# Two-layer network: attention with pooling, cross-attention, feed-forward, and gated delta rule

A Trainium2 kernel in Tile, and a series of changes to it. Each change is traced through the code, then its result is given.

The hidden state stays in SBUF as eight `[P, S]` slices of one tile, and the `proj` methods work on operands split into high and low parts and sum three matmuls per `k` in PSUM. The even layer runs four head pairs through `attend` with a softmax over masked scores, beside four pooling groups. The odd layer runs a gated delta rule over four chunks: it builds decays in `E`, forms `Bh`, inverts 32-row triangular blocks on the vector engine through DRAM staging in `da` and `db`, and scans over `Dv`. Independent projections are generators in a first-in, first-out queue, and `self.fill(amount)` emits at least that many units of them, or all that are left, between the dependent steps. The framework orders each reader behind the writers emitted before it, so the order in which the generators emit decides what a reader sees.

## The inputs

The reference program's inputs, by name, type and shape:

~~~text
x: float32 [1, 512, 1024]
mem: float32 [1, 256, 1024]
mem_norm: float32 [1024]
norm_mix: float32 [2, 1024]
norm_xattn: float32 [2, 1024]
norm_ffn: float32 [2, 1024]
ev_w_in: float32 [1, 1024, 2048]
pool_w: float32 [1, 4, 128, 128]
pool_scale: float32 [1, 512]
ev_w_out: float32 [1, 1024, 1024]
od_w_in: float32 [1, 1024, 3080]
sgu_ln_g: float32 [1, 512]
sgu_ln_b: float32 [1, 512]
sgu_w: float32 [1, 4, 128, 128]
sgu_b: float32 [1, 4, 128]
dn_conv: float32 [1, 4, 1536]
dn_a_log: float32 [1, 4]
dn_dt_bias: float32 [1, 4]
dn_norm_g: float32 [1, 128]
od_w_out: float32 [1, 1024, 1024]
xattn_wq: float32 [2, 1024, 1024]
xattn_wkv: float32 [2, 1024, 2048]
xattn_wo: float32 [2, 1024, 1024]
ffn_w_up: float32 [2, 1024, 5632]
ffn_conv: float32 [2, 3, 5632]
ffn_w_down: float32 [2, 2816, 1024]
final_norm: float32 [1024]
~~~

## The kernel

This version passes the check below. Parts that the changes do not touch are left out, as marked.

~~~python
from collections import deque
from contextlib import ExitStack
import concourse.bass as bass
import concourse.tile as tile
from concourse import mybir
F32 = mybir.dt.float32
F32R = mybir.dt.float32r
I32 = mybir.dt.int32
BF16 = mybir.dt.bfloat16
AF = mybir.ActivationFunctionType
ALU = mybir.AluOpType
AX = mybir.AxisListType.X
PSUM = bass.MemoryType.PSUM
P = 128
S = 512
D = 1024
KT = D // P
TT = S // P
M = 256
EPS = 1e-6
DFF = 2816
FT = DFF // P
SPLIT = 5
PB = 2
WB = 3, 3, 2
KB = 2
FILL_QT = 7
FILL_AV = 6
FILL_INV = 2.7
FILL_LEV = 1.5
FILL_SCAN = 2
THIRDS = ((0, 8), (8, 15), (15, 22))
POOL_WINDOWS = (2, 4, 8, 16)
def f32(ap):
    return ap.bitcast(F32)
class Kernel:
    def __init__(self, ctx, tc, ins, out, dumps=None):
        self.ctx, self.tc, self.nc = ctx, tc, tc.nc
        self.i, self.out, self.dumps = ins, out, dumps or {}
        pool = lambda name, bufs, **kw: ctx.enter_context(tc.tile_pool(name=name, bufs=bufs, **kw))
# ... lines 41 to 53 left out
    def later(self, *gens):
        self.queue.extend(gens)
    def fill(self, amount):
        while amount > 0 and self.queue:
            done = next(self.queue[0], None)
            if done is None:
                self.queue.popleft()
            else:
                amount -= done
    def finish_gen(self, gen):
        while gen in self.queue:
            self.fill(1)
    def drain(self):
        while self.queue:
            self.fill(1)
    def n(self, s):
        self.uid += 1
        return f"{s}_{self.uid}"
    def mm(self):
        return self.ps_mm.tile([P, 512], F32, tag="mm", name=self.n("mm"))
    def sc(self):
        return self.ps_sc.tile([P, 512], F32, tag="sc", name=self.n("sc"))
    def pt(self):
        return self.ps_pt.tile([P, 512], F32, tag="pt", name=self.n("pt"))
    def tmp(self, shape=(P, S), tag="t", bufs=None, dt=F32, pool=None):
        return (pool or self.wk).tile(list(shape), dt, tag=tag, bufs=bufs, name=self.n(tag))
    def tiny(self, w, tag, bufs=2):
        return self.small.tile([P, w], F32, tag=tag, bufs=bufs, name=self.n(tag))
    def split(self, h, l, src, scale=None, sub=None):
        nc = self.nc
        if scale is None:
            nc.scalar.copy(h, src)
            (sub or nc.vector).tensor_sub(l, src, f32(h))
        else:
            nc.scalar.activation(h, src, AF.Copy, scale=scale)
            nc.vector.scalar_tensor_tensor(l, src, scale, f32(h), op0=ALU.mult, op1=ALU.subtract)
    def mm3(self, ps, lh, ll, rh, rl, start, stop):
        t = self.nc.tensor
        t.matmul(ps, lh, rh, start=start, stop=False)
        t.matmul(ps, lh, rl, start=False, stop=False)
        t.matmul(ps, ll, rh, start=False, stop=stop)
    def fetch(self, src):
        raw = self.wraw.tile([P, 1024], F32, tag="raw", name=self.n("wr"))
        self.nc.sync.dma_start(raw[:, :src.shape[-1]], src)
        return raw
    def wload(self, src, sub=None, raw=None, parts=1):
# ... lines 100 to 102 left out
        h = self.wsp.tile([P, 1024], F32R, tag="wh", name=self.n("wh"))
        l = self.wsp.tile([P, 1024], F32R, tag="wl", bufs=WB[2], name=self.n("wl"))
# ... lines 105 to 122 left out
    def proj(self, src, xs, n=S, sub=None, between={}):
        h, l = self.wload(src, sub)
        ps = self.mm()
        for k, (xh, xl) in enumerate(xs):
            if k in between:
                between[k]()
            c = slice(k * P, (k + 1) * P)
            self.mm3(ps[:, :n], h[:, c], l[:, c], xh, xl, k == 0, k == len(xs) - 1)
        return ps
    def proj_late(self, srcs, xs):
        ws = [(*self.wload(src), self.mm()) for src in srcs]
        K = len(xs)
        for ks in (range(K - 1), range(K - 1, K)):
            for h, l, ps in ws:
                for k in ks:
                    c = slice(k * P, (k + 1) * P)
                    self.mm3(ps, h[:, c], l[:, c], *xs[k], k == 0, k == K - 1)
        return [ps for _, _, ps in ws]
    def proj_gen(self, src, xs, done, n=S, sub=None):
        h, l = self.wload(src, sub)
        ps = self.mm()
        for k, (xh, xl) in enumerate(xs):
            c = slice(k * P, (k + 1) * P)
            self.mm3(ps[:, :n], h[:, c], l[:, c], xh, xl, k == 0, k == len(xs) - 1)
            if k == len(xs) - 1:
                done(ps)
            yield n / S
    def proj_tok_gen(self, srcs, xs, nt, done, sub=None):
        ps = [self.mm() for _ in range(nt)]
        for m, src in enumerate(srcs):
            h, l = self.wload(src, sub)
            for j in range(2):
                k = 2 * m + j
                xh, xl = xs[k]
                c = slice(j * 512, (j + 1) * 512)
                for t in range(nt):
                    q = slice(t * P, t * P + P)
                    self.mm3(ps[t], xh[:, q], xl[:, q], h[:, c], l[:, c], k == 0, k == KT - 1)
                    if k == KT - 1:
                        done(t, ps[t])
                    yield 1
    def proj_tok(self, srcs, xs, nt=TT, sub=None, raws=(), banks=None):
        ps = banks or [self.mm() for _ in range(nt)]
        for m, src in enumerate(srcs):
            h, l = self.wload(src, sub, *((raws[m], 2) if m < len(raws) else ()))
            for j in range(2):
                k = 2 * m + j
                xh, xl = xs[k]
                c = slice(j * 512, (j + 1) * 512)
                for t in range(nt):
                    q = slice(t * P, (t + 1) * P)
                    self.mm3(ps[t], xh[:, q], xl[:, q], h[:, c], l[:, c], k == 0, k == KT - 1)
        return ps
    def rsqrt(self, v, w, tag):
        nc = self.nc
        iv = self.small.tile([P, w], I32, tag="rsq_i", name=self.n("rsqi"))
        r = self.tiny(w, "rsq_r")
        nc.vector.tensor_scalar(iv, v.bitcast(I32), 1, None, op0=ALU.logical_shift_right)
        nc.vector.tensor_scalar(r.bitcast(I32), iv, -1, 0x5F3759DF, op0=ALU.mult, op1=ALU.add)
        for it in range(3):
            a = self.tiny(w, "rsq_a")
            nc.vector.tensor_mul(a, r, r)
            b = self.tiny(w, "rsq_b")
            nc.vector.scalar_tensor_tensor(b, v, -0.5, a, op0=ALU.mult, op1=ALU.mult)
            r2 = self.tiny(w, tag if it == 2 else "rsq_r")
            nc.vector.scalar_tensor_tensor(r2, b, 1.5, r, op0=ALU.add, op1=ALU.mult)
            r = r2
        return r
    def norm_begin(self, gain):
        self.g, self.acc, self.xs = gain, self.tmp(tag="acc", bufs=1), [None] * KT
    def norm_tile(self, k):
        nc = self.nc
        h = self.h[k]
        xh = self.xp.tile([P, S], F32R, tag="xh", name=self.n("xh"))
        xl = self.xp.tile([P, S], F32R, tag="xl", name=self.n("xl"))
        self.split(xh, xl, h, scale=self.g[:, k:k + 1])
        self.xs[k] = (xh, xl)
        self.sumsq(h, slice(0, S), k == 0)
    def sumsq(self, h, q, first):
        nc, acc = self.nc, self.acc[:, q]
        if first:
            nc.scalar.square(acc, h)
        else:
            sq = self.tmp(tag="sq")[:, q]
            nc.scalar.square(sq, h)
            nc.vector.tensor_add(acc, acc, sq)
# ... lines 209 to 219 left out
    def norm_around(self, srcs, xs):
        got = {}
        def sums():
            got["r"] = self.norm_end()
        def row():
            got["rb"] = self.norm_row(got["r"])
        ps = self.proj(srcs[0], xs, between={KT - 1: sums}), self.proj(srcs[1], xs, between={6: row})
        return ps, got["r"], got["rb"]
    def norm_row(self, r):
        return self.row_bc(r, TT, self.tmp(tag="acc", bufs=1))
    def row_ps(self, r, nt):
        pb = self.pt()
        for t in range(nt):
            self.nc.tensor.transpose(pb[:, t * P:(t + 1) * P], r[:, t:t + 1].to_broadcast([P, P]), self.ident)
        return pb
    def row_bc(self, r, nt, out):
        pb = self.row_ps(r, nt)
        self.nc.scalar.copy(out[:, :nt * P], pb[:, :nt * P])
        return out
    def add_h(self, n, ps):
        self.nc.vector.tensor_add(self.h[n], self.h[n], ps)
    def act_tile(self):
        h = self.act.tile([P, S], F32R, tag="ah", name=self.n("ah"))
        l = self.act.tile([P, S], F32R, tag="al", name=self.n("al"))
        return h, l
    def dump(self, name):
        if name in self.dumps:
            for k in range(KT):
                self.nc.sync.dma_start(self.dumps[name][k * P:(k + 1) * P, :], self.h[k])
    def setup(self):
        nc, i, c = self.nc, self.i, self.const
        self.hall = self.hp.tile([P, KT, S], F32, name="h")
        self.h = [self.hall[:, k, :] for k in range(KT)]
        self.gains = c.tile([P, 8, KT], F32, name="gains")
        nc.scalar.dma_start(self.gains, i["gains"])
        self.first = []
        for k in range(KT):
            if k < 6:
                if k % 2 == 0:
                    self.first.append(self.wraw.tile([P, 1024], F32, tag="raw", name=self.n("wr")))
# ... lines 260 to 262 left out
        self.mem_r = c.tile([P, 2], F32, name="mem_r")
# ... lines 264 to 269 left out
        warm = c.tile([P, 1], F32, name="warm")
        nc.gpsimd.memset(warm, 0.0)
        nc.scalar.activation(warm, warm, AF.Exp)
        self.ident_r = c.tile([P, P], F32R, name="ident")
# ... lines 274 to 277 left out
        self.ones2 = c.tile([P, 2], F32, name="ones2")
        nc.gpsimd.memset(self.ones2, 1.0)
        self.pscale = c.tile([P, 4], F32, name="pscale")
        nc.scalar.dma_start(self.pscale, i["pool_scale"])
    def gain(self, j):
        return self.gains[:, j, :]
    def even(self):
        nc, tc, i = self.nc, self.tc, self.i
        with ExitStack() as st:
            self.act = st.enter_context(tc.tile_pool(name="act_e", bufs=KT))
            ep = st.enter_context(tc.tile_pool(name="ep", bufs=2))
            e1 = st.enter_context(tc.tile_pool(name="e1", bufs=1))
            mp = st.enter_context(tc.tile_pool(name="mem0", bufs=1))
            mask = e1.tile([P, S], BF16, name="mask")
# ... lines 292 to 294 left out
            icnt = e1.tile([P, 16], F32, name="icnt")
# ... lines 296 to 302 left out
            W = i["ev_w"]
# ... lines 304 to 308 left out
            ncq = self.tiny(TT, "ncq", 1)
            nc.vector.tensor_scalar(cq, r, 0.125, None, op0=ALU.mult)
            nc.vector.tensor_scalar(ncq, r, -0.125, None, op0=ALU.mult)
            vs = [None] * TT
            for t in (2, 3, 0, 1):
                vv = e1.tile([P, 4, 2, 2, 64], F32R, tag=f"vv{t}", name=f"vv{t}")
                v4 = pv[t].rearrange("p (r h d) -> p r h d", h=2, d=64)
                for hh in range(2):
                    self.split(vv[:, :, hh, hh], vv[:, :, hh, 1 - hh], v4[:, :, hh], scale=r[:, t:t + 1])
                vs[t] = vv
            b_out, poolw, pooled_t = [], {}, {}
            def pooled(g, w, ps):
                pf = self.tmp(tag="kf", bufs=3)
                nc.vector.tensor_mul(pf, ps, rb)
                cur, sh = pf, 1
                while sh < w:
                    nx = self.tmp(tag="sq")
                    nc.vector.tensor_copy(nx[:, :sh], cur[:, :sh])
                    nc.vector.tensor_add(nx[:, sh:], cur[:, sh:], cur[:, :S - sh])
                    cur, sh = nx, 2 * sh
                po = ep.tile([P, S], F32, tag="po", bufs=1, name=self.n("po"))
                nc.vector.scalar_tensor_tensor(po[:, w:], cur[:, w:], 1.0 / w, pf[:, w:], op0=ALU.mult,
                                               op1=ALU.subtract)
                nc.vector.tensor_mul(po[:, :w], cur[:, :w], icnt[:, :w])
                nc.vector.tensor_sub(po[:, :w], po[:, :w], pf[:, :w])
                pooled_t[g] = po
                poolw[g] = ep.tile([P, P], F32, tag="poolw", bufs=1, name=self.n("poolw"))
                nc.scalar.dma_start(poolw[g], i["pool_w"][:, g, :])
            def pool_tail(g):
                y = self.mm()
                nc.tensor.matmul(y, poolw[g], pooled_t[g], start=True, stop=True)
                bh, bl = self.act_tile()
                self.split(bh, bl, y, scale=self.pscale[:, g:g + 1])
                b_out.append((bh, bl))
                yield 1
            def pool_gen(g):
                return self.proj_gen(W[8 + g], xs, lambda ps: pooled(g, POOL_WINDOWS[g], ps))
            kq = {n: [None] * 4 for n in range(4)}
            def keys(pr, ps):
                kf = self.tmp(tag="kf", bufs=3)
                nc.vector.tensor_mul(kf, ps, rb)
                kh, kl = (ep.tile([P, S], F32R, tag=t, bufs=KB, name=self.n(t)) for t in ("kh", "kl"))
                self.split(kh, kl, kf)
                kq[pr][:2] = kh, kl
            def queries(pr, ps):
                qh, ql = (ep.tile([P, S], F32R, tag=t, bufs=KB, name=self.n(t)) for t in ("qh", "ql"))
                self.split(qh, ql, ps)
                kq[pr][2:] = qh, ql
            def kq_gens(pr):
                return [self.proj_gen(W[4 + pr], xs, lambda ps: keys(pr, ps)),
                        self.proj_gen(W[pr], xs, lambda ps: queries(pr, ps))]
            a_out = []
            def attend(pr):
# ... lines 362 to 365 left out
                pts = [(ep.tile([P, 3, S], F32R, tag="pth", bufs=PB, name=self.n("pth")),
                        ep.tile([P, 3, S], F32R, tag="ptl", bufs=PB, name=self.n("ptl"))) for _ in range(2)]
                def scores(qt):
                    nk = (qt + 1) * P
                    q = slice(qt * P, qt * P + P)
                    ss = [self.sc() for _ in range(2)]
                    for n, (x, y) in enumerate(((qh, kh), (qh, kl), (ql, kh))):
                        for s, w in zip(ss, rows):
                            nc.tensor.matmul(s[:, :nk], x[w, q], y[w, :nk], start=n == 0, stop=n == 2)
                    ps_ = []
                    for s in ss:
                        mx = self.tiny(1, "mx", 4)
                        nc.vector.tensor_tensor_reduce(out=s[:, :nk], in0=s[:, :nk], in1=mask[:, S - nk:], scale=1.0,
                                                       scalar=-3e38, op0=ALU.add, op1=ALU.max, accum_out=mx)
                        nb = self.tiny(1, "nb", 4)
                        nc.vector.tensor_scalar(nb, mx, ncq[:, qt:qt + 1], None, op0=ALU.mult)
                        p = self.tmp(tag="p", bufs=2, pool=ep)
                        sm = self.tiny(1, "sm", 4)
                        nc.scalar.activation(p[:, :nk], s[:, :nk], AF.Exp, bias=nb, scale=cq[:, qt:qt + 1],
                                             accum_out=sm)
                        rs = self.tiny(1, "rs", 4)
                        nc.vector.reciprocal(rs, sm)
                        nc.scalar.activation(p[:, :nk], p[:, :nk], AF.Copy, scale=rs)
                        ps_.append(p)
                    return ps_
                def turn(qt, ps_):
                    q = slice(qt * P, qt * P + P)
                    for p, (pth, ptl) in zip(ps_, pts):
                        t_ = self.pt()
                        for kt in range(qt + 1):
                            nc.tensor.transpose(t_[:, kt * P:(kt + 1) * P], p[:, kt * P:(kt + 1) * P], self.ident)
                        n = min(qt + 1, 3)
                        self.split(pth[:, :n, q], ptl[:, :n, q],
                                   t_[:, :n * P].rearrange("p (k q) -> p k q", q=P))
                        if qt == 3:
                            self.split(pth[:, 1, :P], ptl[:, 1, :P], t_[:, 3 * P:])
                for qt in range(TT):
                    ps_ = scores(qt)
                    self.fill(FILL_QT + (4 if (pr, qt) == (0, 3) else 0))
                    turn(qt, ps_)
                yield
                af = self.tmp(tag="kf", bufs=3)
                for hh, (w, (pth, ptl)) in enumerate(zip(rows, pts)):
                    o = self.mm()
                    for kt in range(TT):
                        a, b = (kt, slice(kt * P, S)) if kt < 3 else (1, slice(0, P))
                        v = vs[kt][:, pr, hh].rearrange("p j d -> p (j d)")
                        for j, pt in enumerate((pth, ptl)):
                            nc.tensor.matmul(o[:, kt * P:], v, pt[:, a, b], start=kt + j == 0, stop=kt + j == TT)
                    nc.scalar.copy(af[w], o[rows[1 - hh]])
                    nc.vector.tensor_add(af[w], af[w], o[w])
                self.split(ah, al, af)
                yield
            keys(0, first[0])
            queries(0, first[1])
            rms = self.mem_rms()
            parts = self.mem_split(
                lambda k: (mp.tile([P, S], F32R, name=f"mh{k}"), mp.tile([P, S], F32R, name=f"ml{k}")))
            def step(gen):
                yield next(gen)
            def mem_part(kind, n):
                if not hasattr(self, "mem_gen"):
                    self.mem_gen = dict(zip("kv", self.mem_gens(0)))
                yield from self.mem_gen[kind][n]
            def mixed(gen, small, at):
                for n, u in enumerate(gen):
                    yield u
                    if n in at:
                        next(small)
            mk_ = [mem_part("k", n) for n in range(KT)]
            plan = [[step(rms)] + kq_gens(1)[1:] + [mixed(pool_gen(0), parts, (1, 4, 7)), mixed(mem_part("v", 0), parts, (2, 6))],
                    [pool_tail(0), pool_gen(1), mem_part("v", 1)], [pool_tail(1), pool_gen(2), *mk_[:4]],
                    [pool_tail(2), pool_gen(3), *mk_[4:], pool_tail(3)]]
            next(rms)
            self.later(kq_gens(1)[0])
            self.fill(6)
            for pr in range(4):
                need = kq_gens(pr + 1) if 0 < pr < 3 else plan[0][1:2] if pr == 0 else []
                self.later(*need * (pr > 0), *plan[pr])
                steps = attend(pr)
                next(steps)
                self.fill(FILL_AV)
                if need:
                    self.finish_gen(need[-1])
                next(steps)
            self.drain()
            self.out_proj(i["ev_w_out"], b_out + a_out, self.gain(2))
    def out_proj(self, W, xs, gain):
        self.norm_begin(gain)
        for n in range(KT):
            ps = self.proj(W[n], xs)
            self.add_h(n, ps)
            self.norm_tile(n)
    def mem_load(self, layer):
        if layer:
            self.kv_tiles(layer)
        self.nc.sync.dma_start(self.mem_x, self.i["memT"])
    def kv_tiles(self, layer):
        self.mem_k = self.kvp.tile([P, KT, M], F32, tag="mk", name=f"mk{layer}")
        self.mem_v = self.kvp.tile([P, 2, 2, 512], F32, tag="mv", name=f"mv{layer}")
        self.mem_x = self.mem_v.rearrange("p t h f -> p (t h f)").rearrange("p (k m) -> p k m", k=KT)
# ... lines 467 to 490 left out
    def mem_gens(self, layer, sub=None):
        nc, i, mk, mv, ms = self.nc, self.i, self.mem_k, self.mem_v, self.ms
        def key(n):
            return self.proj_gen(i["xk"][layer, n], ms, lambda ps: nc.scalar.copy(mk[:, n, :], ps[:, :M]), M, sub)
        def value(hf):
            return self.proj_tok_gen([i["xv"][layer, hf, m] for m in range(4)], ms, 2,
                                     lambda t, ps: nc.scalar.copy(mv[:, t, hf, :], ps), sub)
        return [key(n) for n in range(KT)], [value(hf) for hf in range(2)]
    def xattn(self, layer):
# ... lines 500 to 502 left out
        with ExitStack() as st:
            self.act = st.enter_context(tc.tile_pool(name=f"act_x{layer}", bufs=KT))
            kv = st.enter_context(tc.tile_pool(name=f"kv{layer}", bufs=1))
            ap = st.enter_context(tc.tile_pool(name=f"ap{layer}", bufs=2))
            o_out = []
            def queries(hd):
                qs = []
                for d in range(2):
                    ps = self.proj(wq[2 * hd + d], xs)
                    qh = ap.tile([P, S], F32R, tag=f"qh{d}", name=self.n("xqh"))
                    ql = ap.tile([P, S], F32R, tag=f"ql{d}", name=self.n("xql"))
# ... lines 514 to 523 left out
            for n in range(KT):
                kh = kv.tile([P, M], F32R, name=f"xkh{n}")
                kl = kv.tile([P, M], F32R, name=f"xkl{n}")
                self.split(kh, kl, self.mem_k[:, n, :])
                ks.append((kh, kl))
            for hf in range(2):
                for t in range(2):
                    vh = kv.tile([P, 512], F32R, name=f"xvh{hf}{t}")
                    vl = kv.tile([P, 512], F32R, name=f"xvl{hf}{t}")
# ... lines 533 to 536 left out
            for hd in range(4):
# ... lines 538 to 567 left out
                for m in range(2):
                    ph = ap.tile([P, S], F32R, tag=f"xph{m}", name=self.n("xph"))
                    pl = ap.tile([P, S], F32R, tag=f"xpl{m}", name=self.n("xpl"))
# ... lines 571 to 582 left out
    def ffn(self, layer, gain):
# ... lines 584 to 586 left out
        with ExitStack() as st:
            self.act = st.enter_context(tc.tile_pool(name=f"act_f{layer}", bufs=KT))
            fp = st.enter_context(tc.tile_pool(name=f"fp{layer}", bufs=2))
            cw = fp.tile([P, 2 * FT, 3], F32, tag="cw", name=f"cw{layer}", bufs=1)
# ... lines 591 to 593 left out
            for th, (a, b) in enumerate(THIRDS):
                acts = []
                for j in range(a, b):
                    ys = []
                    for part in range(2):
                        ps = self.proj(up[j, part], xs) if j else first[part]
                        hf = fp.tile([P, S], F32, tag=f"hf{part}", name=self.n("hf"))
# ... lines 601 to 609 left out
                    sg = fp.tile([P, S], F32, tag="sg", name=self.n("sg"))
# ... lines 611 to 630 left out
    def odd(self):
        nc, tc, i = self.nc, self.tc, self.i
        W = i["od_w"]
        xs = self.xs
        with ExitStack() as st:
            st.enter_context(tc.manual_schedule(engines={mybir.EngineType.PE, mybir.EngineType.Pool}))
            dn = st.enter_context(tc.tile_pool(name="dn", bufs=1))
            self.act = st.enter_context(tc.tile_pool(name="act_o", bufs=4))
            op = st.enter_context(tc.tile_pool(name="op", bufs=1))
            o2 = st.enter_context(tc.tile_pool(name="o2", bufs=2))
            b8 = st.enter_context(tc.tile_pool(name="b8", bufs=1))
            dp = st.enter_context(tc.tile_pool(name="dram", bufs=1, space=bass.MemoryType.DRAM))
            def big(name, tag=None, dt=F32, shape=(P, 4, 4, P)):
                return (dn if tag in ("A", "B") else b8).tile(list(shape), dt, tag=tag or name, name=name)
            lng = op.tile([P, 4], F32, name="lng")
            nc.scalar.dma_start(lng, i["ln_g"])
            sgw = op.tile([P, 4, P], F32, name="sgw")
            nc.scalar.dma_start(sgw, i["sgu_w"])
            sgb = op.tile([P, 4, P], F32, name="sgb")
            nc.scalar.dma_start(sgb.rearrange("p g t -> p (g t)"), i["sgu_b"].to_broadcast([P, 512]))
            dconv = op.tile([P, 12, 4], F32, name="dconv")
            nc.scalar.dma_start(dconv, i["dn_conv"])
            alog = op.tile([P, 4], F32, name="alog")
            nc.scalar.dma_start(alog, i["a_log"].to_broadcast([P, 4]))
            dtb = op.tile([P, 4], F32, name="dtb")
            nc.scalar.dma_start(dtb, i["dt_bias"].to_broadcast([P, 4]))
            ng = op.tile([P, 1], F32, name="ng")
            nc.scalar.dma_start(ng, i["dn_norm_g"])
            wba = op.tile([P, KT, 8], F32, name="wba")
            nc.scalar.dma_start(wba, i["w_ba"])
            ones = self.ones2[:, 0:1].to_broadcast([P, P])
            def tri(name, strict, upper, dt=F32):
                t = op.tile([P, P], dt, name=name)
                s = 1 if upper else -1
                nc.gpsimd.memset(f32(t), 1.0)
                nc.gpsimd.affine_select(out=t, in_=f32(t), compare_op=ALU.is_gt if strict else ALU.is_ge, fill=0.0,
                                        base=0, pattern=[[s, P]], channel_multiplier=-s)
                return t
            def conv_silu(tile_no, ps, out):
                hf = self.tmp(tag="kf", bufs=3)
                nc.vector.tensor_mul(hf, ps, rb)
                w = dconv[:, tile_no, :]
                y = self.pt()
                nc.scalar.activation(y, hf, AF.Copy, scale=w[:, 3:4])
                for tap in (2, 1, 0):
                    sh = 3 - tap
                    nc.vector.scalar_tensor_tensor(y[:, sh:], hf[:, :S - sh], w[:, tap:tap + 1], y[:, sh:],
                                                   op0=ALU.mult, op1=ALU.add)
                nc.scalar.activation(out, y, AF.Silu)
            t16 = lambda name, tag=None: op.tile([P, 4, 4], F32, tag=tag or name, name=name)
# ... lines 681 to 695 left out
            for k in range(KT):
                for j in range(2):
                    nc.tensor.matmul(ps, wb[:, k, :], xs[k][j], start=k + j == 0, stop=k + j == KT)
            ba = self.tmp(tag="sq")
            nc.vector.tensor_mul(ba[:16], ps[:16], rb[:16])
            def key(hd):
                return self.proj_gen(W[4 + hd], xs,
                                     lambda ps: conv_silu(4 + hd, ps, kT[:, hd].rearrange("p c t -> p (c t)")))
            vts, qT = {}, big("qT")
            def value(hd):
                def done(ps):
                    vts[hd] = self.tmp(tag="kf", bufs=3)
                    conv_silu(8 + hd, ps, vts[hd])
                return self.proj_gen(W[8 + hd], xs, done)
            def value_turn(hd):
                pk = self.pt()
                for c in range(4):
                    nc.tensor.transpose(pk[:, c * P:(c + 1) * P], vts[hd][:, c * P:(c + 1) * P], self.ident)
                for c in range(4):
                    nc.scalar.activation(Dv[:, c, hd, :], pk[:, c * P:(c + 1) * P], AF.Copy, scale=rki[:, c, hd:hd + 1])
            def query(hd):
                return self.proj_gen(W[hd], xs, lambda ps: conv_silu(hd, ps, qT[:, hd].rearrange("p c t -> p (c t)")))
            def query_turn(hd):
                pk = self.pt()
                for c in range(4):
                    nc.tensor.transpose(pk[:, c * P:(c + 1) * P], qT[:, hd, c, :], self.ident)
                sq = self.tmp(tag="sq")
                nc.scalar.square(sq, pk)
                nc.vector.reduce_sum(nq[:, :, hd], sq.rearrange("p (c d) -> p c d", c=4), axis=AX)
            def query_key(hd):
                pk = self.sc()
                for c in range(4):
                    nc.tensor.matmul(pk[:, c * P:(c + 1) * P], kT[:, hd, c, :], qT[:, hd, c, :], start=True, stop=True)
                nc.vector.tensor_mul(E[:, :, hd, :], E[:, :, hd, :], ph4(pk))
            gn = big("gn")
            def gate():
                return self.proj_tok_gen(
                    [i["od_wg"][m] for m in range(4)], xs, TT,
                    lambda t, ps: nc.scalar.activation(gn[:, t].rearrange("p h d -> p (h d)"), ps, AF.Silu,
                                                       scale=r[:, t:t + 1]))
            got = {}
            parts = self.mem_split(lambda k: self.act_tile())
            def gate_parts():
                for n, u in enumerate(gate()):
                    yield u
                    if n in (11, 16, 21, 26, 31):
                        next(parts)
            def mem_part(kind, n):
                if not got:
                    next(parts, None)
                    got["k"], got["v"] = self.mem_gens(1)
                yield from got[kind][n]
            def stream(items):
                left = deque()
                for gen, *posts in items:
                    for n, u in enumerate(gen):
                        yield u
                        if n == 2 and len(left) > 2:
                            for post in left.popleft():
                                post()
                                yield 0.5
                    left.append(posts)
                for posts in left:
                    for post in posts:
                        post()
                        yield 0.5
            turn = lambda f, *a: lambda: f(*a)
            parts_of = {}
            def rows(gen, t):
                gen = parts_of.setdefault("v", gen)
                for _ in range(4):
                    u = next(gen, None)
                    if u is None:
                        return
                    yield u
            items = [(key(2),), (key(3),), (gate_parts(),)]
            for hd in range(4):
                items += [(value(hd), turn(value_turn, hd)), (mem_part("k", hd),)]
            for hd in range(4):
                items += [(query(hd), turn(query_turn, hd), turn(query_key, hd)), (mem_part("k", 4 + hd),)]
            items += [(rows(mem_part("v", 0), t),) for t in range(4)]
            self.later(stream(items))
            self.fill(8)
            pb = self.pt()
            for c in range(4):
                nc.tensor.transpose(pb[:, 16 * c:16 * c + 16], ba[:16, c * P:(c + 1) * P], self.ident[:16, :16])
            bt = op.tile([P, 4, 8], F32, name="bt")
# ... lines 783 to 785 left out
            beta = t16("beta")
            nc.scalar.activation(beta, bt[:, :, 0:4], AF.Exp, scale=-1.0)
            nc.vector.tensor_scalar(beta, beta, 1.0, None, op0=ALU.add)
            nc.vector.reciprocal(beta, beta)
            av, e_, u_, d_, l_, z_, g_ = (t16(x) for x in ("av", "e_", "u_", "d_", "l_", "z_", "g_"))
            ea = op.tile([P, 4], F32, name="ea")
# ... lines 792 to 806 left out
            neg = op.tile([P, P], F32R, name="neg")
# ... lines 808 to 814 left out
            eg = op.tile([P, 3, 4, 4], F32, name="eg")
# ... lines 816 to 818 left out
            ghr = op.tile([P, 4, 4], F32R, name="ghr")
# ... lines 820 to 825 left out
            E = big("E")
# ... lines 827 to 830 left out
            def decays(c):
                Gh = o2.tile([P, 4, P], F32R, tag="a", name=self.n("Gh"), bufs=1)
                Gl = o2.tile([P, 4, P], F32R, tag="b", name=self.n("Gl"), bufs=1)
                nc.vector.tensor_mul(Gh, lb, f32(ghr)[:, c, :, None].to_broadcast([P, 4, P]))
                nc.vector.tensor_mul(Gl, lb, glo[:, c, :, None].to_broadcast([P, 4, P]))
                return Gh, Gl
            def decays_exp(c, Gh, Gl):
                pd = self.sc()
                nc.tensor.matmul(pd, gtr, Gh.rearrange("p h t -> p (h t)"), start=True, stop=False)
                nc.tensor.matmul(pd, gtr, Gl.rearrange("p h t -> p (h t)"), start=False, stop=False)
                nc.tensor.matmul(ph4(pd), self.ident_r, neg[:, None, :].to_broadcast([P, 4, P]), start=False, stop=True)
                nc.scalar.activation(E[:, c].rearrange("p h t -> p (h t)"), pd, AF.Exp)
            def keys_turn(c):
                pk = self.pt()
                for hd in range(4):
                    nc.tensor.transpose(pk[:, hd * P:(hd + 1) * P], kT[:, hd, c, :], self.ident)
                nc.scalar.copy(Kt[:, c].rearrange("p h d -> p (h d)"), pk)
                sq = self.tmp(tag="sq")
                nc.scalar.square(sq, pk)
                nc.vector.reduce_sum(nk[:, c, :], sq.rearrange("p (h d) -> p h d", h=4), axis=AX)
            for c in range(4):
                G = decays(c)
                self.fill(4)
                decays_exp(c, *G)
                if c < 2:
                    keys_turn(2 * c)
                    keys_turn(2 * c + 1)
            nc.vector.tensor_scalar(nk, nk, EPS, None, op0=ALU.add)
            rk = self.rsqrt(fl(nk), 16, "rk")
            cj = t16("cj")
            rki = t16("rki")
            nc.vector.tensor_mul(fl(cj), rk, rk)
            nc.vector.tensor_mul(cj, cj, beta)
            nc.vector.tensor_mul(fl(rki), rk, fl(nk))
            da = dp.tile([4, 16, 32, 32], F32, name="da")
            db = dp.tile([2, 4, 16, 16, 32], F32, name="db")
            lanes = big("lanes", "C", F32, (P, 2, 32, 32))
            for c in range(4):
                self.fill(2)
                pk = self.sc()
                for hd in range(4):
                    nc.tensor.matmul(pk[:, hd * P:(hd + 1) * P], kT[:, hd, c, :], kT[:, hd, c, :], start=True,
                                     stop=True)
                for hd in range(4):
                    q = slice(hd * P, (hd + 1) * P)
                    nc.scalar.activation(pk[:, q], pk[:, q], AF.Copy, scale=cj[:, c, hd:hd + 1])
                nc.vector.tensor_mul(Bh[:, c], ph4(pk), E[:, c])
            for q in range(4):
                nc.sync.dma_start(da[q].rearrange("n j i -> j n i"),
                                  Bh[q * 32:q * 32 + 32].rearrange("p c h i -> p (c h) i")[:, :, q * 32:q * 32 + 32])
            for o in range(2):
                nc.sync.dma_start(lanes[o * 64:o * 64 + 64, 0].rearrange("p j i -> p (j i)"),
                                  da.rearrange("q n j i -> (q n) (j i)"))
            L, U = lanes[:, 0], lanes[:, 1, :16]
            nc.gpsimd.memset(U, 0.0)
            for o in range(2):
                nc.gpsimd.memset(U[o * 64:o * 64 + 64].rearrange("p j i -> p (j i)")[:, o:512:34], 1.0)
            self.fill(6)
            for c in range(3):
                nc.gpsimd.tensor_mul(Kt[:, c], Kt[:, c], eg[:, 1, c, :, None].to_broadcast([P, 4, P]))
            self.fill(10)
            for j in range(31):
                w, m = 31 - j, j // 2 + 1
                pr = self.tmp(tag="sq")[:, :m * w].rearrange("p (c i) -> p c i", i=w)
                mul = nc.vector.tensor_mul(pr, U[:, :m, j:j + 1].to_broadcast([P, m, w]),
                                           L[:, j:j + 1, j + 1:].to_broadcast([P, m, w]))
                if j == 0:
                    tc.keep_in_program_order(mul)
                nc.vector.tensor_sub(U[:, :m, j + 1:], U[:, :m, j + 1:], pr)
                self.fill(FILL_INV)
                if j == 15:
                    Ub = big("Ub")
                    nc.gpsimd.memset(Ub, 0.0)
            self.fill(5)
            for o in range(2):
                nc.sync.dma_start(db[o].rearrange("q n j i -> (q n) (j i)"),
                                  U[o * 64:o * 64 + 64].rearrange("p j i -> p (j i)"))
            for q in range(4):
                for o in range(2):
                    nc.sync.dma_start(
                        Ub[q * 32 + o:q * 32 + 32:2].rearrange("p c h i -> p (c h) i")[:, :, q * 32:q * 32 + 32],
                        db[o, q].rearrange("n j i -> j n i"))
            m64 = op.tile([P, P], BF16, name="m64")
            m128 = op.tile([P, P], BF16, name="m128")
            for m_, blk in ((m64, 32), (m128, 64)):
                nc.gpsimd.memset(m_, 0.0)
                for q in range(P // (2 * blk)):
                    a = 2 * blk * q
                    nc.gpsimd.memset(m_[a + blk:a + 2 * blk, a:a + blk], 1.0)
            nc.gpsimd.tensor_mul(sgw, sgw, le[:, None, :].to_broadcast([P, 4, P]))
            nc.vector.tensor_scalar(nq, nq, EPS, None, op0=ALU.add)
            rq = self.rsqrt(fl(nq), 16, "rq")
            qa = t16("qa")
            qa2 = t16("qa2")
            nc.vector.tensor_scalar(fl(qa), rq, P ** -0.5, None, op0=ALU.mult)
            nc.vector.tensor_scalar(fl(qa2), rq, P ** -0.5, None, op0=ALU.mult)
            nc.vector.scalar_tensor_tensor(qa2, qa2, 1.0 / P, qa, op0=ALU.mult, op1=ALU.mult)
            self.fill(16)
            zt = big("zt", "C", F32, (P, 4, 512))
            vns = [zt[:, t, :] for t in range(TT)]
            mv = op.tile([P, 4, 2], F32, name="mv")
            def gelu_stats(t, ps):
                nc.scalar.activation(vns[t], ps, AF.Gelu_apprx_tanh, scale=r[:, t:t + 1])
                bs = self.tiny(6, "bs")
                nc.vector.bn_stats(bs, vns[t])
                nc.vector.bn_aggr(mv[:, t, :], bs)
            def spatial():
                yield from self.proj_tok_gen([i["od_wz"][m] for m in range(4)], xs, TT, gelu_stats)
                vv = self.tiny(4, "vv")
                nc.vector.tensor_scalar(vv, mv[:, :, 1], EPS, None, op0=ALU.add)
                rv = self.rsqrt(vv, 4, "rv")
                for t in range(TT):
                    zv = vns[t]
                    nc.vector.tensor_scalar(zv, zv, mv[:, t, 0:1], rv[:, t:t + 1], op0=ALU.subtract, op1=ALU.mult)
            self.later(spatial(), mem_part("v", 1))
            Tb = big("Tb", "B")
            for c in range(4):
                nc.vector.transpose(Tb[:, c].rearrange("p h t -> p (h t)"), Ub[:, c].rearrange("p h t -> p (h t)"))
            def level_y(m_, c):
                py = self.sc()
                for hd in range(4):
                    nc.tensor.matmul(py[:, hd * P:(hd + 1) * P], Bh[:, c, hd, :], Tb[:, c, hd, :], start=True,
                                     stop=True)
                Y = o2.tile([P, 4, P], F32, tag="d", name=self.n("Y"))
                nc.vector.tensor_mul(Y, ph4(py), m_[:, None, :].to_broadcast([P, 4, P]))
                return Y
# ... lines 957 to 981 left out
            for c in range(4):
# ... lines 983 to 995 left out
                X = Dv[:, c]
# ... lines 997 to 999 left out
                vt = o2.tile([P, 4, P], F32, tag="a", name=self.n("vt"), bufs=1)
                nc.vector.tensor_mul(vt, ph4(pv), cj[:, c, :, None].to_broadcast([P, 4, P]))
                self.fill(FILL_SCAN)
                if c < 3:
# ... lines 1004 to 1007 left out
                    Sn = o2.tile([P, 4, P], F32, tag="d", name=self.n("S"))
# ... lines 1009 to 1040 left out
            def out_turn(c):
                pd = self.pt()
                for hd in range(4):
                    nc.tensor.transpose(pd[:, hd * P:(hd + 1) * P], Dv[:, c, hd, :], self.ident)
                cs = slice(c * P, (c + 1) * P)
                self.split(dh[:, :, cs], dl[:, :, cs], ph4(pd), scale=ng)
# ... lines 1047 to 1050 left out
            def units_of(g):
                ps = self.proj(W[12 + g], xs)
                uf = self.tmp(tag="kf", bufs=3)
                nc.vector.tensor_mul(uf, ps, rb)
                nc.scalar.activation(uf, uf, AF.Gelu_apprx_tanh)
                return uf
# ... lines 1057 to 1084 left out
    def finish(self, down, off, acts):
# ... lines 1086 to 1113 left out
        def scale_out(q, pb):
            rb = self.tmp(tag="kf", bufs=3)
            nc.scalar.copy(rb[:, :M], pb[:, :M])
            for n in (6, 0, 2, 4):
                h = self.hall[:, n:n + 2, q]
                (nc.gpsimd if n == 6 else nc.vector).tensor_mul(
                    h, h, (rb if n == 6 else pb)[:, None, :M].to_broadcast([P, 2, M]))
                (nc.sync if n % 4 else nc.scalar).dma_start(
                    self.out[n * P:(n + 2) * P, q].rearrange("(k p) t -> p k t", p=P), h)
        with self.tc.tile_pool(name="last", bufs=1) as lp:
            for n in range(SPLIT):
                product(n, slice(0, S))
            for n in range(SPLIT, KT):
                raw = self.fetch(down[n][:, off:])
                wh, wl = (lp.tile([P, K * P], F32R, name=f"{x}{n}") for x in ("lastwh", "lastwl"))
# ... lines 1129 to 1132 left out
            def sums():
                got["r"] = self.norm_end(2, acc=self.acc[:, qs[0]], more=sq)
            def row():
                got["pb"] = self.row_ps(got["r"], 2)
# ... lines 1137 to 1155 left out
def _tiles(w):
    k, n = w.shape
    return w.reshape(k // P, P, n // P, P).transpose(2, 1, 0, 3).reshape(n // P, P, k)
def _moving(w):
    return w.reshape(4, 2, P, 512).transpose(0, 2, 1, 3).reshape(4, P, 1024)
def _cols(v):
    return v.reshape(-1, P).T
# ... lines 1163 to 1186 left out
def kernel(**inputs):
# ... lines 1188 to 1192 left out
    ins = {k: nc.dram_tensor(f"in_{k}", v.shape, mybir.dt.from_np(v.dtype), kind="ExternalInput").ap()
           for k, v in arrays.items()}
    out = nc.dram_tensor("out_T", (D, S), F32, kind="ExternalOutput").ap()
# ... lines 1196 to 1200 left out
~~~

## The check

Each version is built for the chip and then run in the instruction-level simulator with its race detector on. The run must end, and the outputs must be finite and agree with the reference within bounds. A version can fail by a data race (a PSUM bank conflict among them), a semaphore race, a deadlock, NaN or inf, wrong values, a read of memory that it has not written, or a refusal by the build. The simulator fills memory that was never written with NaN and refuses most reads of bytes that still belong to an earlier tile. Tile gives a tile its slot at its first write; tiles of one tag take their slots in the order in which the code first writes them, while other ready work may be reordered; a deadlock over slots is found when the kernel is built.

## Change 1, to the kernel above

~~~diff
--- before.py
+++ after.py
@@ -401,7 +401,7 @@
                             self.split(pth[:, 1, :P], ptl[:, 1, :P], t_[:, 3 * P:])
                 for qt in range(TT):
                     ps_ = scores(qt)
-                    self.fill(FILL_QT + (4 if (pr, qt) == (0, 3) else 0))
+                    self.fill(FILL_QT)
                     turn(qt, ps_)
                 yield
                 af = self.tmp(tag="kf", bufs=3)
@@ -427,13 +427,13 @@
                 if not hasattr(self, "mem_gen"):
                     self.mem_gen = dict(zip("kv", self.mem_gens(0)))
                 yield from self.mem_gen[kind][n]
-            def mixed(gen, small, at):
+            def mixed(gen, small):
                 for n, u in enumerate(gen):
                     yield u
-                    if n in at:
-                        next(small)
+                    if n % 2:
+                        next(small, None)
             mk_ = [mem_part("k", n) for n in range(KT)]
-            plan = [[step(rms)] + kq_gens(1)[1:] + [mixed(pool_gen(0), parts, (1, 4, 7)), mixed(mem_part("v", 0), parts, (2, 6))],
+            plan = [[step(rms)] + kq_gens(1)[1:] + [mixed(pool_gen(0), parts), mixed(mem_part("v", 0), parts)],
                     [pool_tail(0), pool_gen(1), mem_part("v", 1)], [pool_tail(1), pool_gen(2), *mk_[:4]],
                     [pool_tail(2), pool_gen(3), *mk_[4:], pool_tail(3)]]
             next(rms)
~~~

The change steps `parts` on every odd unit of `pool_gen(0)` and `mem_part("v", 0)`, tolerates its exhaustion, and drops the four extra fill units at `(pr, qt) == (0, 3)`. Two things are to be checked: whether every `ms` tile is split from `mem_x` before `mem_part("v", 0)` uses it, and whether work left queued after the smaller fill leaves `attend` its `kq` tiles and `mm` banks.

`proj_gen` yields 8 units, and `mem_part("v", 0)` yields 16, two per `k`. The replaced code has stepped `parts` three times before value units 0 to 2, four times before 3 to 6 and five times from 7 on, and `even` takes no sixth step. The new code takes four steps inside `pool_gen(0)`, then one after each odd value unit: four before units 0 and 1, five before 2 and 3, more later. No unit sees fewer splits. Units 14 and 15 alone copy into `mem_v`, of which `mem_x` is a view. `next(small, None)` absorbs the end.

The fills around `attend(0)` now ask for 34 units instead of 38. The queue is first in, first out, so any remaining value units run first in `attend(1)`. `finish_gen(need[-1])` still completes the next pair's tiles, and with `KB = 2` a third set replaces tiles whose scores are already emitted. At `pr == 1`, 16 + 1 + 8 units precede `mem_part("v", 1)`, so its two `mm` tiles were already open beside `o = self.mm()`. `self.drain()` empties the rest.

Verdict: it passes the check.

Result: the version passed the check.

## Change 2, to the kernel above

~~~diff
--- before.py
+++ after.py
@@ -772,8 +772,9 @@
             for hd in range(4):
                 items += [(value(hd), turn(value_turn, hd)), (mem_part("k", hd),)]
             for hd in range(4):
-                items += [(query(hd), turn(query_turn, hd), turn(query_key, hd)), (mem_part("k", 4 + hd),)]
-            items += [(rows(mem_part("v", 0), t),) for t in range(4)]
+                items += [(query(hd), turn(query_turn, hd)), (mem_part("k", 4 + hd),)]
+            for t in range(4):
+                items += [(rows(mem_part("v", 0), t), turn(query_key, t))]
             self.later(stream(items))
             self.fill(8)
             pb = self.pt()
@@ -852,9 +853,10 @@
                 G = decays(c)
                 self.fill(4)
                 decays_exp(c, *G)
-                if c < 2:
-                    keys_turn(2 * c)
-                    keys_turn(2 * c + 1)
+                if c > 1:
+                    keys_turn(2 * c - 4)
+                    keys_turn(2 * c - 3)
+            self.fill(2)
             nc.vector.tensor_scalar(nk, nk, EPS, None, op0=ALU.add)
             rk = self.rsqrt(fl(nk), 16, "rk")
             cj = t16("cj")
~~~

The change moves the `query_key` calls behind the four `rows` pieces of `mem_part("v", 0)`, moves the `keys_turn` calls to the last two `decays` rounds, and adds a `self.fill(2)`. Two things are to be checked: whether each `query_key` multiplies `E` after `Bh` has read it and before the scan does, and whether all of `nk` and `Kt` is written before its first reader.

`stream` runs an item's posts at unit 2 of the third item after it, and those of the last three items after all the items. The first `query_key` stood behind 120 units; as a post of the first `rows` piece it stands behind 163, while only two fill units are added ahead of the `Bh` loop. `Bh` therefore still reads `E` first. The whole stream is 166 units: 160 of products and 12 posts of 0.5. In the kernel above `query_turn(3)` stands behind 156 units and has to precede `EPS` on `nq`, so the fills reach that far there. By `self.fill(16)` the stream is exhausted, and all four multiplies of `E` are emitted before the scan.

`keys_turn(2 * c - 4)` and `keys_turn(2 * c - 3)` cover chunks 0 and 1 at `c = 2`, and 2 and 3 at `c = 3`. Before the first of them `fill(8)` and three `fill(4)` run 20 units, while `key(2)` and `key(3)` need 16, so their `kT` heads are written. All of `nk` and `Kt` is written inside the loop. `EPS` on `nk` and the `gpsimd` scaling of `Kt` both stand after it.

Verdict: it passes the check.

Result: the version passed the check.

## Change 3, to the kernel above

~~~diff
--- before.py
+++ after.py
@@ -711,8 +711,8 @@
                 pk = self.pt()
                 for c in range(4):
                     nc.tensor.transpose(pk[:, c * P:(c + 1) * P], vts[hd][:, c * P:(c + 1) * P], self.ident)
-                for c in range(4):
-                    nc.scalar.activation(Dv[:, c, hd, :], pk[:, c * P:(c + 1) * P], AF.Copy, scale=rki[:, c, hd:hd + 1])
+                nc.vector.tensor_mul(Dv[:, :, hd, :], pk.rearrange("p (c d) -> p c d", c=4),
+                                     rki[:, :, hd:hd + 1].to_broadcast([P, 4, P]))
             def query(hd):
                 return self.proj_gen(W[hd], xs, lambda ps: conv_silu(hd, ps, qT[:, hd].rearrange("p c t -> p (c t)")))
             def query_turn(hd):
@@ -722,11 +722,12 @@
                 sq = self.tmp(tag="sq")
                 nc.scalar.square(sq, pk)
                 nc.vector.reduce_sum(nq[:, :, hd], sq.rearrange("p (c d) -> p c d", c=4), axis=AX)
-            def query_key(hd):
+            def query_key(c):
                 pk = self.sc()
-                for c in range(4):
-                    nc.tensor.matmul(pk[:, c * P:(c + 1) * P], kT[:, hd, c, :], qT[:, hd, c, :], start=True, stop=True)
-                nc.vector.tensor_mul(E[:, :, hd, :], E[:, :, hd, :], ph4(pk))
+                for hd in range(4):
+                    nc.tensor.matmul(pk[:, hd * P:(hd + 1) * P], kT[:, hd, c, :], qT[:, hd, c, :], start=True,
+                                     stop=True)
+                nc.vector.tensor_mul(E[:, c], E[:, c], ph4(pk))
             gn = big("gn")
             def gate():
                 return self.proj_tok_gen(
@@ -738,7 +739,7 @@
             def gate_parts():
                 for n, u in enumerate(gate()):
                     yield u
-                    if n in (11, 16, 21, 26, 31):
+                    if n % 8 == 7:
                         next(parts)
             def mem_part(kind, n):
                 if not got:
~~~

The change scales `Dv` with one vector multiply per head, makes `query_key` work on one chunk across all heads, and steps `parts` on every eighth unit of `gate_parts`. Two things are to be checked: whether `qT` of all four heads is written before each `query_key(c)` reads it, and whether the remaining `next(parts)` calls complete every `ms` tile before `mem_gens(1)` work reads it.

`stream` runs an item's posts at unit 2 of the third item after it, since `left` must hold more than two entries. `query_key(0)` is a post of `query(0)`, which is followed by `mem_part("k", 4)`, `query(1)` and `mem_part("k", 5)`. It is emitted inside that last item, when only `query(0)` and `query(1)` have put `conv_silu` results into `qT`; `query(2)` is the next item. The new body multiplies by `qT[:, hd, c, :]` for all four heads. At `hd = 2` it reads a part of `qT` that nothing has written. The tile has had its slot since head 0's write, but those bytes still hold an earlier tile, and no emitted write exists to wait for. A chip would multiply stale data.

`parts` is stepped at units 7, 15, 23 and 31 of the gate's 32, and `next(parts, None)` makes five steps before `self.mem_gens(1)`. `even` steps the same `mem_split` five times and then uses all eight `ms` pairs, so this place holds. The fault is the read of `qT` in `query_key(0)`.

Verdict: it reads memory that it has not written, or goes out of bounds.

Result: the version read memory that it had not written, or went out of bounds.

~~~text
RuntimeError: Attempt to read data for sbuf tensor qT_6654 (id: 1048) accessed memory that's potentially conflicting with
  - xql_619_2934 (line 513, 
~~~

## Change 4, on top of change 2

~~~diff
--- before.py
+++ after.py
@@ -26,7 +26,7 @@
 KB = 2
 FILL_QT = 7
 FILL_AV = 6
-FILL_INV = 2.7
+FILL_INV = 2.9
 FILL_LEV = 1.5
 FILL_SCAN = 2
 THIRDS = ((0, 8), (8, 15), (15, 22))
@@ -401,7 +401,7 @@
                             self.split(pth[:, 1, :P], ptl[:, 1, :P], t_[:, 3 * P:])
                 for qt in range(TT):
                     ps_ = scores(qt)
-                    self.fill(FILL_QT + (4 if (pr, qt) == (0, 3) else 0))
+                    self.fill(FILL_QT)
                     turn(qt, ps_)
                 yield
                 af = self.tmp(tag="kf", bufs=3)
@@ -427,13 +427,13 @@
                 if not hasattr(self, "mem_gen"):
                     self.mem_gen = dict(zip("kv", self.mem_gens(0)))
                 yield from self.mem_gen[kind][n]
-            def mixed(gen, small, at):
+            def mixed(gen, small):
                 for n, u in enumerate(gen):
                     yield u
-                    if n in at:
-                        next(small)
+                    if n % 2:
+                        next(small, None)
             mk_ = [mem_part("k", n) for n in range(KT)]
-            plan = [[step(rms)] + kq_gens(1)[1:] + [mixed(pool_gen(0), parts, (1, 4, 7)), mixed(mem_part("v", 0), parts, (2, 6))],
+            plan = [[step(rms)] + kq_gens(1)[1:] + [mixed(pool_gen(0), parts), mixed(mem_part("v", 0), parts)],
                     [pool_tail(0), pool_gen(1), mem_part("v", 1)], [pool_tail(1), pool_gen(2), *mk_[:4]],
                     [pool_tail(2), pool_gen(3), *mk_[4:], pool_tail(3)]]
             next(rms)
@@ -711,8 +711,8 @@
                 pk = self.pt()
                 for c in range(4):
                     nc.tensor.transpose(pk[:, c * P:(c + 1) * P], vts[hd][:, c * P:(c + 1) * P], self.ident)
-                for c in range(4):
-                    nc.scalar.activation(Dv[:, c, hd, :], pk[:, c * P:(c + 1) * P], AF.Copy, scale=rki[:, c, hd:hd + 1])
+                nc.vector.tensor_mul(Dv[:, :, hd, :], pk.rearrange("p (c d) -> p c d", c=4),
+                                     rki[:, :, hd:hd + 1].to_broadcast([P, 4, P]))
             def query(hd):
                 return self.proj_gen(W[hd], xs, lambda ps: conv_silu(hd, ps, qT[:, hd].rearrange("p c t -> p (c t)")))
             def query_turn(hd):
@@ -722,11 +722,12 @@
                 sq = self.tmp(tag="sq")
                 nc.scalar.square(sq, pk)
                 nc.vector.reduce_sum(nq[:, :, hd], sq.rearrange("p (c d) -> p c d", c=4), axis=AX)
-            def query_key(hd):
+            def query_key(c):
                 pk = self.sc()
-                for c in range(4):
-                    nc.tensor.matmul(pk[:, c * P:(c + 1) * P], kT[:, hd, c, :], qT[:, hd, c, :], start=True, stop=True)
-                nc.vector.tensor_mul(E[:, :, hd, :], E[:, :, hd, :], ph4(pk))
+                for hd in range(4):
+                    nc.tensor.matmul(pk[:, hd * P:(hd + 1) * P], kT[:, hd, c, :], qT[:, hd, c, :], start=True,
+                                     stop=True)
+                nc.vector.tensor_mul(E[:, c], E[:, c], ph4(pk))
             gn = big("gn")
             def gate():
                 return self.proj_tok_gen(
@@ -738,7 +739,7 @@
             def gate_parts():
                 for n, u in enumerate(gate()):
                     yield u
-                    if n in (11, 16, 21, 26, 31):
+                    if n % 8 == 7:
                         next(parts)
             def mem_part(kind, n):
                 if not got:
@@ -750,7 +751,7 @@
                 for gen, *posts in items:
                     for n, u in enumerate(gen):
                         yield u
-                        if n == 2 and len(left) > 2:
+                        if n == 2 and len(left) > 1:
                             for post in left.popleft():
                                 post()
                                 yield 0.5
@@ -865,18 +866,19 @@
             nc.vector.tensor_mul(cj, cj, beta)
             nc.vector.tensor_mul(fl(rki), rk, fl(nk))
             da = dp.tile([4, 16, 32, 32], F32, name="da")
-            db = dp.tile([2, 4, 16, 16, 32], F32, name="db")
+            db = dp.tile([4, 16, 32, 32], F32, name="db")
             lanes = big("lanes", "C", F32, (P, 2, 32, 32))
+            self.fill(2)
             for c in range(4):
-                self.fill(2)
+                if c == 2:
+                    self.fill(2)
                 pk = self.sc()
                 for hd in range(4):
                     nc.tensor.matmul(pk[:, hd * P:(hd + 1) * P], kT[:, hd, c, :], kT[:, hd, c, :], start=True,
                                      stop=True)
                 for hd in range(4):
-                    q = slice(hd * P, (hd + 1) * P)
-                    nc.scalar.activation(pk[:, q], pk[:, q], AF.Copy, scale=cj[:, c, hd:hd + 1])
-                nc.vector.tensor_mul(Bh[:, c], ph4(pk), E[:, c])
+                    nc.vector.scalar_tensor_tensor(Bh[:, c, hd, :], pk[:, hd * P:(hd + 1) * P], cj[:, c, hd:hd + 1],
+                                                   E[:, c, hd, :], op0=ALU.mult, op1=ALU.mult)
             for q in range(4):
                 nc.sync.dma_start(da[q].rearrange("n j i -> j n i"),
                                   Bh[q * 32:q * 32 + 32].rearrange("p c h i -> p (c h) i")[:, :, q * 32:q * 32 + 32])
@@ -904,14 +906,10 @@
                     Ub = big("Ub")
                     nc.gpsimd.memset(Ub, 0.0)
             self.fill(5)
-            for o in range(2):
-                nc.sync.dma_start(db[o].rearrange("q n j i -> (q n) (j i)"),
-                                  U[o * 64:o * 64 + 64].rearrange("p j i -> p (j i)"))
+            nc.sync.dma_start(db.rearrange("q n j i -> (q n) (j i)"), U.rearrange("p j i -> p (j i)"))
             for q in range(4):
-                for o in range(2):
-                    nc.sync.dma_start(
-                        Ub[q * 32 + o:q * 32 + 32:2].rearrange("p c h i -> p (c h) i")[:, :, q * 32:q * 32 + 32],
-                        db[o, q].rearrange("n j i -> j n i"))
+                nc.sync.dma_start(Ub[q * 32:q * 32 + 32].rearrange("p c h i -> p (c h) i")[:, :, q * 32:q * 32 + 32],
+                                  db[q].rearrange("n j i -> j n i"))
             m64 = op.tile([P, P], BF16, name="m64")
             m128 = op.tile([P, P], BF16, name="m128")
             for m_, blk in ((m64, 32), (m128, 64)):
@@ -927,7 +925,7 @@
             nc.vector.tensor_scalar(fl(qa), rq, P ** -0.5, None, op0=ALU.mult)
             nc.vector.tensor_scalar(fl(qa2), rq, P ** -0.5, None, op0=ALU.mult)
             nc.vector.scalar_tensor_tensor(qa2, qa2, 1.0 / P, qa, op0=ALU.mult, op1=ALU.mult)
-            self.fill(16)
+            self.fill(9)
             zt = big("zt", "C", F32, (P, 4, 512))
             vns = [zt[:, t, :] for t in range(TT)]
             mv = op.tile([P, 4, 2], F32, name="mv")
~~~

The change retunes fills and `parts` steps, makes `query_key` per chunk, runs `stream` posts sooner, moves scaling to the vector engine, and reshapes `db` with fewer DMAs. Two things are to be checked: whether the `U`-to-`db` and `db`-to-`Ub` transfers agree in shape and row order with the 128-partition `U`, and whether every `query_turn` writes `nq` before `EPS` is added to it.

`U` is still `lanes[:, 1, :16]`: 128 partitions of 16 rows by 32. The memset on `[:, o:512:34]` fixes its layout: partition `o * 64 + l`, row `m`, holds row 2m + o of lane l's inverse. The new `db` is viewed as [64, 1024] and `U` as [128, 512]. Both have 65,536 elements, carried in flat order, so lane l of `db` takes rows 0 to 15 from partition 2l and rows 16 to 31 from partition 2l + 1. Lane 0 receives the even rows of lanes 0 and 1, and every odd row ends in lanes 32 to 63. `Ub` partition 1 receives row 2, whose one is in column 2. The blocks are not unit-triangular inverses.

With `len(left) > 1`, `query_turn(3)` stands behind 150.5 units, against 154.5 in the version it starts from. The fills around `Bh` drop from eight units to four, and each `FILL_INV` still takes at least three. `nq` is therefore complete before `EPS`. All bytes are written, but `Tb` and the scan use a scrambled inverse, so the output is far from the reference.

Verdict: it gives wrong values.

Result: the version gave wrong values.

~~~text
output 0 (1, 512, 1024): relative error 6.884e-01 (under 2e-2 is asked for); farthest at (0, 389, 394): 8.038599014282227 for -2.0969350337982178
~~~
